# A change to a kernel

A Trainium2 kernel in raw Bass. Each change is traced through the code before it is run; then its result is given, and at the end why.

## The inputs

From the reference program:

~~~python
D_MODEL = 1024
BATCH = 1
SEQ = 128
DEPTH = 2
DEC_BATCH = 1
DEC_SEQ = 512
PAST_LEN = 128
GRID_W = 64
N_HEADS = 8
HEAD_DIM = 64
W_ATT = N_HEADS * HEAD_DIM
NA_ROWS = 8
NA_COLS = 16
NA_SPAN = 2 * NA_COLS
ROPE_BASE = 10000.0
Q_BLOCK = 128
W_CONV = 512
CONV_K = 31
W_POOL = 512
POOL_WINDOWS = (2, 4, 8, 16)
POOL_GROUP = W_POOL // len(POOL_WINDOWS)
W_SGU = 512
SGU_GROUPS = 4
SGU_GROUP_W = W_SGU // SGU_GROUPS
SGU_CHUNK = 128
N_BRANCH = 4
BRANCH_W = 512
N_EXPERTS = 16
EC_CAPACITY = 2
D_EXPERT = 1024
EPS = 1e-6
NEG_INF = -1e30
IN_SIZES = (W_ATT, W_ATT, W_ATT, 2 * W_CONV, W_POOL, W_SGU, W_SGU, N_BRANCH * D_MODEL)
D_IN = sum(IN_SIZES)
IN_SPLITS = tuple(int(s) for s in np.cumsum(IN_SIZES)[:-1])
kernel_name = "hybrid_diffusion_parallel_mixer_step"
_drawn_inputs = setup_inputs
def setup_inputs(seed: int = 0) -> dict:
    key = jax.random.key(seed)
    ks = iter(jax.random.split(key, 40))
    nrm = lambda shape, s: jax.random.normal(next(ks), shape, jnp.float32) * s
    D = D_MODEL
    return {
        'x_prompt': nrm((BATCH, SEQ, D), 1.0),
        'x_sample': nrm((DEC_BATCH, DEC_SEQ, D), 1.0),
        'cache_k': nrm((DEC_BATCH, DEPTH, N_HEADS, PAST_LEN, HEAD_DIM), 1.0),
        'cache_v': nrm((DEC_BATCH, DEPTH, N_HEADS, PAST_LEN, HEAD_DIM), 1.0),
        'c': nrm((DEC_BATCH, D), 1.0),
        'c_ctx': nrm((D,), 1.0),
        'w_ada': nrm((DEPTH, D, 6 * D), 0.5 * D ** -0.5),
        'b_ada': nrm((DEPTH, 6 * D), 0.02),
        'norm1_g': 1.0 + nrm((DEPTH, D), 0.02),
        'w_in': nrm((DEPTH, D, D_IN), D ** -0.5),
        'rpb': nrm((DEPTH, N_HEADS, 2 * NA_ROWS - 1, 2 * NA_COLS - 1), 0.1),
        'conv_w': nrm((DEPTH, CONV_K, W_CONV), CONV_K ** -0.5),
        'conv_b': nrm((DEPTH, W_CONV), 0.02),
        'conv_ln_g': 1.0 + nrm((DEPTH, W_CONV), 0.02),
        'conv_ln_b': nrm((DEPTH, W_CONV), 0.02),
        'pool_w': nrm((DEPTH, len(POOL_WINDOWS), POOL_GROUP, POOL_GROUP), POOL_GROUP ** -0.5),
        'pool_scale': 1.0 + nrm((DEPTH, W_POOL), 0.02),
        'sgu_ln_g': 1.0 + nrm((DEPTH, W_SGU), 0.02),
        'sgu_ln_b': nrm((DEPTH, W_SGU), 0.02),
        'sgu_w': nrm((DEPTH, SGU_GROUPS, SGU_CHUNK, SGU_CHUNK), SGU_CHUNK ** -0.5),
        'sgu_b': 1.0 + nrm((DEPTH, SGU_GROUPS, SGU_CHUNK), 0.02),
        'w_branch': nrm((DEPTH, N_BRANCH, BRANCH_W, D), BRANCH_W ** -0.5),
        'w_out': nrm((DEPTH, D, D), D ** -0.5),
        'norm2_g': 1.0 + nrm((DEPTH, D), 0.02),
        'w_router': nrm((DEPTH, D, N_EXPERTS), D ** -0.5),
        'w1': nrm((DEPTH, N_EXPERTS, D, D_EXPERT), D ** -0.5),
        'w3': nrm((DEPTH, N_EXPERTS, D, D_EXPERT), D ** -0.5),
        'w2': nrm((DEPTH, N_EXPERTS, D_EXPERT, D), D_EXPERT ** -0.5),
        'final_g': 1.0 + nrm((D,), 0.02),
    }
def setup_inputs(seed=0):
    import zlib
    import numpy as np
    out = dict(_drawn_inputs(seed))
    spreads = {}
    factors = {'cache_k': 3.915,
     'cache_v': 3.288,
     'norm1_g': 2.902,
     'rpb': 8.0,
     'conv_b': 7.116,
     'conv_ln_g': 8.0,
     'conv_ln_b': 21.395,
     'pool_scale': 8.0,
     'sgu_ln_g': 8.0,
     'sgu_ln_b': 8.0,
     'sgu_b': 8.0,
     'norm2_g': 6.863,
     'final_g': 7.448}
    for name, (base, spread) in spreads.items():
        noise = np.random.default_rng([zlib.crc32(name.encode()), seed]).standard_normal(out[name].shape)
        drawn = base * np.exp(spread * noise) if base else spread * noise
        out[name] = __import__('jax').numpy.asarray(drawn.astype(out[name].dtype))
    for name, factor in factors.items():
        out[name] = (out[name] * factor).astype(out[name].dtype)
    return out
~~~

## The kernel

This version passes the check below. Parts that the changes do not touch are left out, as marked.

~~~python
from contextlib import ExitStack
import numpy as np
import concourse.bass as bass
from concourse import mybir
F32 = mybir.dt.float32
U32 = mybir.dt.uint32
I32 = mybir.dt.int32
ALU = mybir.AluOpType
ACT = mybir.ActivationFunctionType
AX = mybir.AxisListType.X
P = 128
LAYERS = 2
D = 1024
# ... lines 14 to 17 left out
TT = TOK // P
# ... lines 19 to 30 left out
NE = 16
CAPL, CAPC = 2 * LAT // NE, 2 * CTX // NE
CAP = CAPL + CAPC
# ... lines 34 to 42 left out
ACT_CHUNKS = 2
WIDE = 48
# ... lines 45 to 56 stand in the diff
PROJ = 2 * len(PAIRED)
MIX_ORDER = []
GATE_PAIRS = KC // 2 * 4
HK = KC // 2
for _l in range(LAYERS):
    _order = [("ada", _n) for _n in range(ADA_EARLY[0])] if _l == 0 else []
    for _name in PHASES:
        _n = ada_phase(_l, _name)
        _order += [(_name, 0)] if (_l, _name) != (0, "conv0") else []
        _order += [("ada", _n)] if _n is not None else []
# ... lines 67 to 73 stand in the diff
PAIR_SLOTS = [(2, 0), (2, 0)]
SUM_SLOT = 1
ADA_SLOTS = (0, 1, 2, 0)
# ... lines 77 to 84 stand in the diff
        BLOCK_AT[l][block] = len(SLOT_OF)
    FILL_OF.append(SLOT_OF.count(slot))
    SLOT_OF.append(slot)
for _l in range(LAYERS):
    MIX_AT.append(len(SLOT_OF))
    for _n, _b in enumerate(MIX_ORDER[_l]):
        if _b[0] in PHASE_SLOT:
            _slot = PHASE_SLOT[_b[0]]
        elif _b[0] == "ada":
            _slot = ada_slot(_l, _b[1])
        else:
            _slot = SUM_SLOT if _b[0] == "sums" or _b == ("out", 0) else PAIR_SLOTS[_l][0 if _b[0] == "out" else _b[1] % 2]
        take(_slot, _l, _b)
    for _n, _b in enumerate(NEXT_ADA if _l == 0 else []):
        take(ADA_SLOTS[_n], 1, _b)
# ... lines 100 to 105 stand in the diff
    return k // 2 + 1 if (l, norm) == (0, 0) else 4 + 2 * l + norm
SQUARES = [("in", 0), ("conv", 0), ("mix", 0), ("in", 1), ("conv", 1), ("mix", 1), ("in", 2)]
# ... lines 108 to 130 left out
    at, out = 0, {}
# ... lines 132 to 145 left out
def step_kernel(nc, a):
    with ExitStack() as ctx:
# ... lines 148 to 165 left out
        small = sb("small", 112)
        PS = [ctx.enter_context(nc.psum_tensor(f"ps{i}", [P, 2, 512], F32)) for i in range(4)]
# ... lines 168 to 173 left out
        ones, ident, perm = con("ones", P), con("ident", P), con("perm", P)
        cosT, sinT = con("cos", LAT), con("sin", LAT)
        mod3 = mod[:, :].rearrange("p (c g) -> p c g", g=2)
# ... lines 177 to 185 left out
        vT = br_att
        first_block = region_x[:, 1024:5120]
# ... lines 188 to 193 stand in the diff
        psum_a = region_r[:, 4 * PLEN:5 * PLEN]
        psum_b = region_r[:, 5 * PLEN:6 * PLEN]
# ... lines 196 to 199 left out
        val = region_r[:, 2048:4608].rearrange("p (t c) -> p t c", t=TT)
# ... lines 201 to 265 left out
        index = region_r[0:NE, 1536:1536 + CAP].bitcast(I32)
# ... lines 267 to 286 left out
        S = {n: sem(n) for n in names}
# ... lines 288 to 294 left out
            def link(ins, name=own):
                eng.wait_ge(S[name], inc(ins, name))
# ... lines 297 to 302 left out
        def _(sp):
            def load(n, src):
                s = SLOT_OF[n]
                sp.wait_ge(slot_used[s], FILL_OF[n] + 1)
                sp.dma_start(slots[s][:, 0:src.shape[1]], src).then_inc(slot_loaded[s], 16)
# ... lines 308 to 310 left out
            for slot in range(len(slots)):
                sp.sem_inc(slot_used[slot], 1)
            for l in range(LAYERS):
# ... lines 314 to 319 left out
                def load_expert(n):
                    load(EXP_AT[l] + n, expert_block(n))
                whole = 0
                for n, (name, p) in enumerate(MIX_ORDER[l]):
                    if name == "sums":
                        continue
                    load(MIX_AT[l] + n, a["w_pair"][l, p] if name == "pair" else a[f"w_mix{l}"][whole])
# ... lines 327 to 334 left out
                if l == 0:
                    for n, b in enumerate(NEXT_ADA[:SLOTS]):
                        load(BLOCK_AT[1][b], a["w_ada"][n])
                for n in range(2, EXP_BLOCKS * NE):
                    if SLOT_OF[EXP_AT[l] + n] == SLOTS + 2:
                        need("ctx_out_done", 2)
                    load_expert(n)
# ... lines 342 to 347 stand in the diff
            sp.wait_ge(stored, 16 * KC)
            sp.wait_ge(kv_stored, 2 * 16 * LAYERS)
        @block.tensor
        def _(pe):
            pending = []
            def mm(*args, **kw):
# ... lines 354 to 365 left out
            def over_partitions(ps, total, ranges, done):
                for b, t0, t1 in ranges:
                    last = (pe.matmul if b else mm)(ps[:, b, 0:t1 - t0], ones, total[:, t0:t1], start=True, stop=True)
                last.then_inc(done, 1)
            def norm_sum(key):
                if key[0] == "mix":
                    pe.wait_ge(S["square_used"], ADD_AT[key] + KC - 1)
                    mm(PS[2][:, 0, :], ones, rstd[:, 0:LAT], start=True, stop=True).then_inc(S["norm_sum"], 1)
# ... lines 374 to 379 left out
                for step, (name, n, k) in enumerate((("sq_dve", 1, 5), ("sq_act", 3, 2), ("sq_pool", 1, 1), ("sq_sum", 1, 7))):
                    need(name, n)
                    for b, t0, t1 in columns("half"):
                        last = (pe.matmul if step else mm)(PS[1][:, b, 0:t1 - t0], ones, x_sq[:, k, t0:t1], start=step == 0, stop=step == 3)
# ... lines 384 to 388 left out
            def layer(l):
                need = needs(pe, l)
                block_at = BLOCK_AT[l]
# ... lines 392 to 395 left out
                def tile_slot():
                    n = tile[0]
                    tile[0] += 1
# ... lines 399 to 405 stand in the diff
                def project(w, m, split):
                    ps = tile_slot()
                    for k in range(KC):
                        if tile[0] == 1:
                            h_chunk("in", l, k)
                        for b, t0, t1 in columns(split):
                            args = dict(start=k == 0, stop=k == KC - 1)
# ... lines 413 to 422 stand in the diff
                            ps[32 * g:32 * (g + 1), 0, :], cond[:, 2 * k:2 * k + 32], w[:, k, :], start=k < 4,
                            stop=k >= 4, tile_position=(0, 32 * g))
                    last.then_inc(S["ada_rows"], 1)
                    read(BLOCK_AT[l]["ada", n])
                def ada_turn(l, n, ps, row):
                    pe.wait_ge(S["ada_row_in"], ADA_BLOCKS * l + n + 1)
# ... lines 429 to 439 stand in the diff
                    def quarter(n, m):
                        for k in (2 * n, 2 * n + 1):
                            if m == 0:
                                h_chunk("in", 0, k)
                            for b, t0, t1 in columns("group"):
                                last = mm(tiles[m][:, b, 0:t1 - t0], first_w[:, k, m * P:(m + 1) * P], h[:, k, t0:t1],
# ... lines 446 to 448 left out
                    def first_turn(n):
                        if n:
                            pe.wait_ge(S["ada_part_in"], n)
                        ada_turn(0, n, PS[3], ada_row)
                    pe.wait_ge(start_in, 16)
                    norm_sum(("in", 0))
                    ada_rows(0, 0, PS[3])
                    first_turn(0)
                    pe.wait_ge(first_in, 16)
                    for n in range(4):
                        quarter(n, 0)
                        if n < 3:
                            ada_rows(0, n + 1, PS[3])
                        quarter(n, 1)
# ... lines 463 to 468 stand in the diff
                        project(w, m, "group")
                    if m == 2:
                        ada_ps = tile_slot()
                        ada_beside_rows("conv0", ada_ps)
                ada_beside_turn("conv0", ada_ps)
                if l:
                    read(block_at["conv0", 0])
                w = weights(block_at["conv1", 0])
                for m in range(4):
                    project(w, m, "group")
                    if m == 1:
                        ada_ps = tile_slot()
                        ada_beside_rows("conv1", ada_ps)
                    if m == 2:
                        ada_beside_turn("conv1", ada_ps)
                read(block_at["conv1", 0])
                sums = block_at["sums", 0]
                left, right = slice(0, HALF), slice(HALF, TOK)
                def gate_step(bank, w, src, start):
                    for k in range(HK):
                        ins = (pe.matmul if k == HK - 1 else mm)(
# ... lines 490 to 492 left out
                def proj_pair(q, in_mid=None, in_late=None):
# ... lines 494 to 502 left out
                    else:
                        pe.wait_ge(S["ada_part_in"], ADA_BLOCKS * l + ADA_EARLY[l] + 2)
# ... lines 505 to 539 left out
                for q, phase in ((0, "pool"), (2, "u")):
                    proj_pair(q)
                    if phase == "pool":
                        need("conv_sig", 2 * BC)
                    ada_beside_rows(phase, PS[2])
                    proj_pair(q + 1, lambda: ada_beside_turn(phase, PS[2]))
                    read(block_at[phase, 0])
                w = weights(block_at["v", 0])
                for t in range(TT):
# ... lines 549 to 555 stand in the diff
                    last.then_inc(S["tile_done"], 1)
                    if t == 1:
                        ada_beside_rows("v", PS[3])
# ... lines 559 to 565 stand in the diff
                    conv_sum("conv_mean")
                def conv_variance():
# ... lines 568 to 585 left out
                def turn_values():
                    need("v_in", 2 * PAIRS)
                    for t in range(TT):
# ... lines 589 to 592 left out
                        for m in range(PAIRS):
                            last = pe.transpose(PS[3][:, t % 2, m * P:(m + 1) * P], vT[:, m, t * P:(t + 1) * P], ident)
# ... lines 595 to 635 left out
                def scores(u):
# ... lines 637 to 639 left out
                    else:
                        need("cache_in", 32)
                        need("sgu_ready", BC)
                        pe.wait_ge(S["ada_part_in"], ADA_BLOCKS * (l + 1))
# ... lines 644 to 828 left out
                def next_ada(*steps):
                    for step, n in steps:
# ... lines 831 to 834 left out
                        else:
                            pe.wait_ge(S["ada_part_in"], ADA_BLOCKS * (l + 1) + n)
# ... lines 837 to 851 left out
                def context_sum():
                    need("ctx_squared", 2)
                    for k in range(KC):
                        last = (mm if k < KC - 1 else pe.matmul)(
                            PS[2][:, 1, 0:CTX], ones, ctx_sq[:, k, :], start=k == 0, stop=k == KC - 1)
                    last.then_inc(S["ctx_norm_sum"], 1)
                def turn_tokens(first, rows, n, done):
                    for t in (range(LAT // P) if first else (LAT // P,)):
                        last = pe.transpose(PS[2][0:n, t // 4, (t % 4) * P:(t % 4 + 1) * P], rows(t), ident)
# ... lines 861 to 881 left out
                y_ps = PS[1][:, 0, 0:HC]
# ... lines 883 to 889 stand in the diff
                def expert_block(n, turns, ps, moving, done):
                    w = weights(EXP_AT[l] + n, turns)
                    for m in range(4):
                        for k in range(KC):
                            for at in range(0, P, WCOLS):
                                z = (m, k, at) == (3, KC - 1, P - WCOLS)
                                ins = (pe.matmul if z else mm)(
# ... lines 897 to 922 left out
                for b in range(LAST_BLOCKS):
# ... lines 924 to 930 stand in the diff
                layer(l)
        @block.scalar
        def _(sc):
# ... lines 934 to 946 left out
            def modulate(l, norm, chunks=range(KC)):
                at = KC * NORM_AT["mix" if norm else "in", l]
                for k in chunks:
                    sc.wait_ge(S["mod_ready"], mods(l, norm, k))
                    sc.wait_ge(S["xr_ready"], at + k + 1)
                    if k < ACT_CHUNKS:
                        sc.activation(h[:, k, LAT:TOK], h[:, k, LAT:TOK], ACT.Identity, scale=msc[:, norm, k, 1:2],
                                      bias=mod3[:, 24 * norm + k, 1:2])
                    sc.activation(h[:, k, 0:LAT], h[:, k, 0:LAT], ACT.Identity, scale=msc[:, norm, k, 0:1],
                                  bias=mod3[:, 24 * norm + k, 0:1]).then_inc(S["h_ready"], 1)
            def ada_rows_in(l, n, ps, row):
                sc.wait_ge(S["ada_rows"], ADA_BLOCKS * l + n + 1)
                sc.activation(row[:, n % 2, :], ps[:, 0, :], ACT.Copy).then_inc(S["ada_row_in"], 1)
            def ada_parts_in(l, n, ps):
                sc.wait_ge(S["ada_turned"], ADA_BLOCKS * l + n + 1)
                if l or n:
                    sc.wait_ge(S["mod_sum"], ADA_BLOCKS * l + n)
                sc.activation(ada_part, ps[:, 1, :].rearrange("p (m g c) -> p m g c", m=4, g=4)[:, :, :, 0:2],
                              ACT.Copy).then_inc(S["ada_part_in"], 1)
            def layer(l):
                need = needs(sc, l)
                def tile_of(phase, m):
# ... lines 969 to 977 stand in the diff
                        .then_inc(S["gate_copy"], 1)
# ... lines 979 to 997 left out
                if l == 0:
# ... lines 999 to 1002 left out
                    ada_rows_in(0, 0, PS[3], ada_row)
                    ada_parts_in(0, 0, PS[3])
                    for n in range(4):
                        modulate(0, 0, (2 * n, 2 * n + 1))
                        if n < 3:
                            ada_rows_in(0, n + 1, PS[3], ada_row)
                            ada_parts_in(0, n + 1, PS[3])
# ... lines 1010 to 1029 left out
                for q in (0, 1):
                    proj_in(q, (lambda: ada_parts_beside("pool", PS[2])) if q % 2 else None)
                    for m in range(2):
                        g, out = 2 * q + m, proj_tile(q, m)
                        sc.activation(zp[:, g, PPAD:PPAD + LAT], out[:, 0:LAT], ACT.Copy).then_inc(S["pool_in"], 1)
                        sc.activation(zp[:, g, PCTX:PCTX + CTX], out[:, LAT:TOK], ACT.Copy).then_inc(S["pool_in"], 1)
# ... lines 1036 to 1074 left out
                def by_group(q, m, dst, ctx_dst, scale, name):
                    out = proj_tile(q, m)
                    sc.activation(group_major(dst), in_rows(out[:, 0:LAT]), ACT.Copy, scale=scale).then_inc(S[name], 1)
                    sc.activation(ctx_dst, out[:, LAT:TOK], ACT.Copy, scale=scale).then_inc(S[name], 1)
# ... lines 1079 to 1130 left out
                def copy_turned(u, hb):
# ... lines 1132 to 1135 left out
                    if hb == 0:
                        sc.activation(sig[:, TOK:TOK + n * P], PS[2][:, 1, 0:n * P], ACT.Copy).then_inc(S["pt_ready"], 1)
# ... lines 1138 to 1141 left out
                    sc.activation(sq[:, 896:896 + n * P], PS[2][:, 1, 0:n * P], ACT.Copy).then_inc(S["pt_ready"], 1)
# ... lines 1143 to 1167 left out
                for p in range(GATE_PAIRS):
# ... lines 1169 to 1202 left out
                    if p == 0:
                        need("v_tok", TT)
                        sc.dma_start(a["new_v"][l], val[:, 4, :]).then_inc(kv_stored, 16)
# ... lines 1206 to 1213 left out
                def logit_rows_in(part):
                    need("logits", part)
                    b, t0, t1 = ((0, 0, LAT), (1, LAT, TOK))[part - 1]
                    sc.activation(logit_flat[:, t0:t1], PS[3][:, b, 0:t1 - t0], ACT.Copy).then_inc(S["logit_rows"], 1)
# ... lines 1218 to 1230 left out
                for k in range(KC):
                    sc.wait_ge(S["mod_ready"], mods(l, 1, k))
                    sc.wait_ge(S["xr_ready"], KC * NORM_AT["mix", l] + k + 1)
                    sc.activation(h[:, k, 0:LAT], h[:, k, 0:LAT], ACT.Identity, scale=msc[:, 1, k, 0:1],
                                  bias=mod3[:, 24 + k, 0:1]).then_inc(S["h_ready"], 1)
# ... lines 1236 to 1242 left out
                for k in range(4):
                    sc.activation(h[:, k, LAT:TOK], h[:, k, LAT:TOK], ACT.Identity, scale=msc[:, 1, k, 1:2],
                                  bias=mod3[:, 24 + k, 1:2]).then_inc(S["hc_act"], 1)
                next_ada(("rows", 0))
                logit_rows_in(2)
                if l + 1 < LAYERS:
# ... lines 1249 to 1253 left out
                take_slots(nc, sc, mybir.EngineType.Activation, index, 0, h, xs, CAPL, CAPL + 5).then_inc(S["xs_first"], 1)
# ... lines 1255 to 1259 left out
                def next_slots(e, c0, c1):
                    if e < NE:
                        return take_slots(nc, sc, mybir.EngineType.Activation, index, e, h, xs_next, c0, c1)
# ... lines 1263 to 1266 left out
                for e in range(1, NE):
                    if e < NE - 1:
                        need("xs_ready", e)
                        next_slots(e + 1, 0, CAP // 2)
                    silu(2 * e)
# ... lines 1272 to 1281 stand in the diff
        def _(v):
            link, inc = linker(v, "dve_step")
# ... lines 1284 to 1299 left out
            def first_modulation(n):
                v.wait_ge(S["mod_sum"], n + 1)
                for at in (2 * n, KC + 2 * n):
                    link(v.tensor_tensor(mod3[:, at:at + 2, :], mod3[:, at:at + 2, :],
                                         par("b_ada", 48)[:, at:at + 2].unsqueeze(2).broadcast_to([P, 2, 2]), ALU.add))
                link(v.scalar_tensor_tensor(msc[:, 0, 2 * n:2 * n + 2, :], mod3[:, KC + 2 * n:KC + 2 * n + 2, :], 1.0,
# ... lines 1306 to 1312 stand in the diff
                link(v.scalar_tensor_tensor(msc[:, norm], mod3[:, 24 * norm + 8:24 * norm + 16, :], 1.0,
                                            par(g, KC).unsqueeze(2).broadcast_to([P, KC, 2]), ALU.add, ALU.mult),
                     "mod_ready")
# ... lines 1316 to 1321 stand in the diff
                    normalised(0, 2)
# ... lines 1323 to 1342 left out
                def conv_input(c):
# ... lines 1344 to 1346 left out
                    ps, yp = PS[TILES.index(tile) % 3], ypad[:, c, :]
# ... lines 1348 to 1433 left out
                for t in range(TT):
                    need("v_turned", t + 1)
                    v.tensor_copy(val[:, t, :], PS[3][:, t % 2, :]).then_inc(S["v_tok"], 1)
# ... lines 1437 to 1631 left out
                take_slots(nc, v, mybir.EngineType.DVE, index, 0, h, xs, CAPL + 5, CAPL + 11).then_inc(S["xs_first"], 1)
                v.tensor_tensor(gates_laid, best.unsqueeze(1).broadcast_to([NE, NE, CAP]),
                                ident[0:NE, 0:NE].unsqueeze(2).broadcast_to([NE, NE, CAP]), ALU.mult).then_inc(S["gates_laid"], 1)
# ... lines 1635 to 1653 left out
                v.sem_inc(S["y_copied"], 1)
                for i in range(HALVES):
# ... lines 1656 to 1668 left out
                    if i == HALVES - 2 and l + 1 < LAYERS:
# ... lines 1670 to 1673 left out
                add_slots(nc, v, mybir.EngineType.DVE, index, NE - 2, x, y_gated, HELPED, CAP).then_inc(S["y_helped"], 1)
                copy_y(HALVES - 2)
                copy_y(HALVES - 1)
                need("y_scaled", HALVES)
                need("y_added", NE - 1)
# ... lines 1679 to 1684 stand in the diff
                link(v.tensor_tensor(x_sq[:, 7, :], x_sq[:, 7, :], x_sq[:, 6, :], ALU.add))
                need("sq_act", 4)
# ... lines 1687 to 1689 left out
                if l + 1 < LAYERS:
                    normalise(("in", l + 1), 4 * l + 5)
            for l in range(LAYERS):
                layer(l)
            inverse_root(("in", LAYERS), 4 * LAYERS + 1)
# ... lines 1695 to 1698 left out
        def _(g):
            link, inc = linker(g, "pool_step")
            def ada_sum(l, n, raw):
                g.wait_ge(S["ada_part_in"], ADA_BLOCKS * l + n + 1)
                link(g.tensor_tensor(ada_part[:, :, 0:2, :], ada_part[:, :, 0:2, :], ada_part[:, :, 2:4, :], ALU.add),
                     "ada_half")
                if n < 4:
                    at, by_pair = raw[:, 0:2 * KC, :].rearrange("p (s c) g -> p s c g", s=2)[:, :, 2 * n:2 * n + 2, :], \
                        ada_part.rearrange("p (s c) h g -> p s c h g", s=2)
                    g.tensor_tensor(at, by_pair[:, :, :, 0, :], by_pair[:, :, :, 1, :], ALU.add).then_inc(S["mod_sum"], 1)
                    return
                g.tensor_tensor(raw[:, 4 * n:4 * n + 4, :], ada_part[:, :, 0, :], ada_part[:, :, 1, :],
                                ALU.add).then_inc(S["mod_sum"], 1)
            def modulate_context(l, norm, chunks=range(KC)):
                at = KC * NORM_AT["mix" if norm else "in", l]
                for k in chunks:
                    if k < ACT_CHUNKS:
                        continue
                    g.wait_ge(S["mod_ready"], mods(l, norm, k))
                    g.wait_ge(S["xr_ready"], at + k + 1)
                    g.tensor_scalar(h[:, k, LAT:TOK], h[:, k, LAT:TOK], msc[:, norm, k, 1:2],
                                    mod3[:, 24 * norm + k, 1:2], ALU.mult, ALU.add).then_inc(S["hc_ready"], 1)
            def layer(l):
# ... lines 1722 to 1730 stand in the diff
                    modulate_context(l, 0)
                at_sums = BLOCK_AT[l]["sums", 0]
# ... lines 1733 to 1741 left out
                g.sem_inc(slot_loaded[SUM_SLOT], 16)
                def weight_sums(q):
                    if q < PROJ:
                        at, w, (sum1, sum2, sum4) = proj_block(l, q), proj_weights(l, q), proj_sums
                    else:
                        at, w, (sum1, sum2, sum4) = BLOCK_AT[l]["pair", q - PROJ], pair_weights(l, q - PROJ)[0], w_sums[l]
# ... lines 1748 to 1765 left out
                def pool_chunk(c):
# ... lines 1767 to 1778 left out
                    for e, (at, apart) in enumerate(((0, PCTX - PPAD), (LAT - 8, PCTX - PPAD - LAT + CTX))):
# ... lines 1780 to 1782 left out
                    n = PLEN - 2 * PPAD
# ... lines 1784 to 1816 stand in the diff
                    low, high = branch_in[n][:, 0:BK, :], branch_in[n][:, BK:BC, :]
                    def free(step):
# ... lines 1819 to 1849 left out
                for p in range(1, GATE_PAIRS):
# ... lines 1851 to 1853 left out
                    if p in (3, 6, 8):
                        head = 2 * (3, 6, 8).index(p) + 2
                        build_bias(head)
                        build_bias(head + 1)
                for k in range(4, KC):
                    g.wait_ge(S["mod_ready"], mods(l, 1, k))
                    need("xc_norm", 1)
                    g.tensor_scalar(h[:, k, LAT:TOK], h[:, k, LAT:TOK], msc[:, 1, k, 1:2],
                                    mod3[:, 24 + k, 1:2], ALU.mult, ALU.add).then_inc(S["hc_pool"], 1)
# ... lines 1863 to 1869 stand in the diff
                def add_rows(e):
# ... lines 1871 to 1877 left out
                    ins = add_slots(nc, g, mybir.EngineType.Pool, index, e, x, y_gated, 0, slots_here)
# ... lines 1879 to 1884 left out
            for l in range(LAYERS):
                layer(l)
def slot_columns(nc, which, index, e, c0, c1):
    for c in range(c0, c1, 8):
        n = min(8, c1 - c)
        _, at = nc.values_load_multi_w_load_instructions(
            index[e:e + 1, c:c + n], engines=(which,), min_val=0, max_val=TOK - 1,
# ... lines 1892 to 1894 left out
def add_slots(nc, eng, which, index, e, x, y_gated, c0, c1):
    for c, token in slot_columns(nc, which, index, e, c0, c1):
        last = eng.tensor_tensor(x[:, :, token], x[:, :, token], y_gated[e % 2][:, :, c:c + 1], ALU.add)
    return last
def take_slots(nc, eng, which, index, e, h, into, c0, c1):
    for c, token in slot_columns(nc, which, index, e, c0, c1):
        if which == mybir.EngineType.Activation:
            last = eng.activation(into[:, :, c:c + 1], h[:, :, token], ACT.Copy)
# ... lines 1903 to 1917 left out
def _constants():
# ... lines 1919 to 1947 left out
    for name, value in (("cos", np.tile(cos, (2, 1))), ("sin", np.tile(sin, (2, 1))), ("ident", np.eye(P)),
                        ("ones", np.ones((P, P))), ("perm", perm), ("mask", mask.reshape(P, -1)),
                        ("edge", np.broadcast_to(edge.reshape(1, -1), (P, 64)))):
# ... lines 1951 to 1958 left out
def _columns(v):
    return np.swapaxes(v.reshape(*v.shape[:-1], -1, P), -1, -2)
def kernel(**inputs):
    import concourse.bacc as bacc
    from concourse.bass_utils import run_bass_kernel_spmd as run
    i = {k: np.asarray(v) for k, v in inputs.items()}
    L = LAYERS
    tokens = np.concatenate([i["x_sample"][0], i["x_prompt"][0]], 0)
# ... lines 1967 to 1969 left out
    w_ada = i["w_ada"]
    first_two = w_ada[:, :, 0:2 * D].reshape(L, D, 2, 4, D // 4).transpose(0, 1, 3, 2, 4).reshape(L, D, 2 * D)
    ada, into = _blocks(np.concatenate([first_two, w_ada[:, :, 2 * D:]], -1)), _blocks(np.concatenate(parts, -1))
    at = {name: n for n, name in enumerate(PHASES)}
    gates = _blocks(w_in[:, :, 4096:], 2 * P).reshape(L, 4, 4, P, 2048)
    branches = np.stack([_blocks(i["w_branch"][:, n], 2 * P) for n in range(4)], 1)
    w_pair = np.concatenate([gates, branches], -1)[:, list(GATE_ORDER)].reshape(L, GATE_PAIRS, P, 3072)
    outs = _blocks(i["w_out"])
    def weight_block(l, name, n):
        if name in at:
# ... lines 1980 to 1986 stand in the diff
    w_exp = w_exp.reshape(L, HALVES + 2, 3, P, 4096)
    w_first, w_last = w_exp[:, 0:2, 0:2].reshape(L, FIRST_BLOCKS, P, 4096), w_exp[:, HALVES:, 2]
    w_exp = w_exp[:, 2:HALVES]
    params = np.zeros((L, P, NPAR), np.float32)
    row = lambda v: np.broadcast_to(v.reshape(L, 1, -1), (L, P, v[0].size))
# ... lines 1992 to 2003 left out
    wide = np.zeros((L, HEADS, 15, 31 + 2 * 24), np.float32)
    wide[..., 24:55] = i["rpb"]
    q = np.arange(P)
    qrow, qcol = (q // 8) % 8, (q // 64) * 8 + q % 8
    at_row = np.arange(ROWS)[None, :] - qrow[:, None] + 7
    at_col = np.arange(WIDE)[None, :] - 16 - qcol[:, None] + 15 + 24
    bias = wide[:, :, at_row[:, :, None], at_col[:, None, :]]
    arrays = {
        "x0": tokens.T.reshape(KC, P, TOK).transpose(1, 0, 2).reshape(P, -1),
        "cond": np.concatenate([np.stack([i["c"][0], i["c_ctx"]], -1).reshape(KC, P, 2).transpose(1, 0, 2)
                                .reshape(P, -1), np.zeros((P, 30), np.float32)], 1),
        "consts": consts, "params": params, "bias": bias,
        "w_conv0": weight_block(0, "conv0", 0), "w_mix0": w_mix[0], "w_mix1": w_mix[1], "w_ada": w_ada, "w_pair": w_pair, "w_exp": w_exp, "w_first": w_first, "w_last": w_last,
# ... lines 2017 to 2032 left out
~~~

## The check

Each version is built for the chip and then run in the instruction-level simulator with its race detector on. The run must end, and the outputs must be finite and agree with the reference within bounds. A version can fail by a data race, a semaphore race, a deadlock, NaN or inf, wrong values, a read of memory that it has not written, or a refusal by the build. The simulator fills memory that was never written with NaN and refuses most reads of bytes that still belong to an earlier tile. The race detector takes semaphore waits and drains, with what follows from them, as order. Queue order serves between TensorE's matmuls and transposes, except in the row-tile case below; on another engine it does not order a compute instruction's write after an earlier compute instruction's read, whatever the distance. It also counts as data races, when nothing orders them, two engines on one PSUM bank and 32-partition quadrant, reads included; two matmuls from different row tiles of one tiling mode into one bank and quadrant; and two Pool instructions in which different Q7 cores both read or both write the same 16 partitions, the cores being counted from each operand's start partition. A wait on an engine's compute instruction covers its earlier compute instructions. Most reads of SBUF or PSUM bytes last written under another tensor's name are refused, padding included.

## Change 1, to the kernel above

~~~diff
--- before.py
+++ after.py
@@ -45,12 +45,15 @@
 WCOLS = 64
 PIECE = 16384
 ADA_BLOCKS = 12
-ADA_EARLY = (4, 4)
+ADA_FIRST = 4
+ADA_EARLY = (4, 9)
 PHASES = ("conv0", "conv1", "pool", "u", "v", "q", "k", "val")
 GATE_ORDER = (2, 3, 1, 0)
 def ada_phase(l, phase):
     n = ADA_EARLY[l] + PHASES.index(phase)
     return n if n < ADA_BLOCKS else None
+def ada_before(l, phase):
+    return ADA_BLOCKS * l + min(ADA_EARLY[l] + PHASES.index(phase), ADA_BLOCKS)
 TILES = [("conv0", 0), ("conv0", 1), ("conv0", 2), ("ada", 4), ("conv0", 3), ("conv1", 0), ("conv1", 1), ("ada", 5),
          ("conv1", 2), ("conv1", 3)]
 PAIRED = ("pool", "u", "q", "k", "val")
@@ -67,7 +70,9 @@
     _order.insert(ADA_EARLY[0] if _l == 0 else 0, ("sums", 0))
     _order += [("pair", _p) for _p in range(GATE_PAIRS)]
     MIX_ORDER.append(_order + [("out", 0), ("out", 1)])
-NEXT_ADA = [("ada", _n) for _n in range(ADA_EARLY[1])]
+NEXT_ADA = [("ada", _n) for _n in range(ADA_FIRST)]
+TAIL_ADA = [("ada", _n) for _n in (5, 6, 4, 7, 8)]
+TAIL_SLOTS = (3, 4, 5, 1, 0)
 EXP_BLOCKS = 6
 FIRST_BLOCKS, LOOP_BLOCKS, LAST_BLOCKS = 4, 3 * (HALVES - 2), 2
 SLOT_OF, FILL_OF, MIX_AT, EXP_AT, BLOCK_AT = [], [], [], [], [{}, {}]
@@ -77,8 +82,10 @@
 EXP_SLOTS = [(3, 4, 5, 1, 2, 0), (3, 4, 0, 1, 5, 2)]
 PHASE_SLOT = dict(conv0=2, conv1=0, pool=2, u=0, v=2, q=0, k=2, val=0)
 def ada_slot(l, n):
-    if n < ADA_EARLY[0]:
+    if n < ADA_FIRST:
         return n % SLOTS
+    if l:
+        return {9: 0, 10: 2, 11: 0}[n]
     return 2 if (l, n) == (0, 4) else {5: 2, 6: 0, 7: 2, 8: 0, 9: 2, 10: 0, 11: 2}.get(n, 0)
 def take(slot, l=None, block=None):
     if block:
@@ -100,6 +107,8 @@
     EXP_AT.append(len(SLOT_OF))
     for _n in range(EXP_BLOCKS * NE):
         take(EXP_SLOTS[_l][_n % EXP_BLOCKS])
+    for _s, _b in zip(TAIL_SLOTS, TAIL_ADA if _l == 0 else []):
+        take(_s, 1, _b)
 def tile_count(phase, m):
     return m + 1 + {"conv0": 0, "conv1": 4, "v": 8}[phase]
 def mods(l, norm, k):
@@ -188,6 +197,9 @@
         ada_row = region_x[:, 0:1024].rearrange("p (b n) -> p b n", b=2)
         ada_row_next = region_r[:, 6016:7040].rearrange("p (b n) -> p b n", b=2)
         mod_next = sig[:, 0:96].rearrange("p (c g) -> p c g", g=2)
+        group_sum = small[:, 68:70]
+        def ada_summed(n):
+            return (PS[0][:, 0, :] if n % 2 else PS[2][:, 1, :])[:, 8 * (n - ADA_FIRST):8 * (n - ADA_FIRST + 1)].rearrange("p (m g) -> p m g", g=2)
         ada_part = small[:, 80:112].rearrange("p (m g c) -> p m g c", m=4, g=4)
         zp = region_r[:, 0:4 * PLEN].rearrange("p (c t) -> p c t", c=BC)
         zp_flat = region_r[:, 0:4 * PLEN]
@@ -342,6 +354,8 @@
                     if (l, n) == (0, 2):
                         for at, b in enumerate(NEXT_ADA[SLOTS:], SLOTS):
                             load(BLOCK_AT[1][b], a["w_ada"][at])
+                for at, b in enumerate(TAIL_ADA if l == 0 else [], ADA_FIRST):
+                    load(BLOCK_AT[1][b], a["w_ada"][at])
             for k in range(KC):
                 sp.wait_ge(out_ready, k + 1)
                 sp.dma_start(a["y"][:, k, :], h[:, k, :]).then_inc(stored, 16)
@@ -399,7 +413,7 @@
                     if n >= 3:
                         name, m = TILES[n - 3]
                         if name == "ada":
-                            pe.wait_ge(S["ada_part_in"], ADA_BLOCKS * l + m + 1)
+                            pe.wait_ge(S["ada_part_in"], ADA_BLOCKS * l + ADA_EARLY[l] + m - 3)
                         else:
                             need(*evacuated(name, m))
                     return PS[n % 3]
@@ -413,10 +427,10 @@
                             at = (ps[:, b, 0:t1 - t0], w[:, k, m * P:(m + 1) * P], h[:, k, t0:t1])
                             last = (pe.matmul if (k, b) == (KC - 1, 1) else mm)(*at, **args)
                     last.then_inc(S["tile_done"], 1)
-                def ada_rows(l, n, ps):
+                def ada_rows(l, n, ps, copied="ada_part_in"):
                     w = weights(BLOCK_AT[l]["ada", n])
                     if n >= 2:
-                        pe.wait_ge(S["ada_part_in"], ADA_BLOCKS * l + n - 1)
+                        pe.wait_ge(S[copied], ADA_BLOCKS * l + n - 1)
                     for k in range(KC):
                         g = k % 4
                         last = (pe.matmul if k == KC - 1 else mm)(
@@ -429,11 +443,19 @@
                     for m in range(4):
                         last = pe.transpose(ps[:, 1, m * P:(m + 1) * P], row[:, n % 2, m * P:(m + 1) * P], ident)
                     last.then_inc(S["ada_turned"], 1)
+                def ada_group_sums(l, n):
+                    pe.wait_ge(S["ada_row_in"], ADA_BLOCKS * l + n + 1)
+                    for m in range(4):
+                        last = (mm if m < 3 else pe.matmul)(ada_summed(n)[:, m, :], ada_row_next[:, n % 2, m * P:(m + 1) * P], group_sum,
+                                         start=True, stop=True)
+                    last.then_inc(S["ada_turned"], 1)
                 def ada_beside_rows(phase, ps):
-                    pe.wait_ge(S["ada_part_in"], ADA_BLOCKS * l + ada_phase(l, phase))
-                    ada_rows(l, ada_phase(l, phase), ps)
+                    if ada_phase(l, phase) is not None:
+                        pe.wait_ge(S["ada_part_in"], ada_before(l, phase))
+                        ada_rows(l, ada_phase(l, phase), ps)
                 def ada_beside_turn(phase, ps):
-                    ada_turn(l, ada_phase(l, phase), ps, ada_row)
+                    if ada_phase(l, phase) is not None:
+                        ada_turn(l, ada_phase(l, phase), ps, ada_row)
                 if l == 0:
                     tiles = [tile_slot() for _ in range(3)]
                     first_w = first_block.rearrange("p (k n) -> p k n", k=KC)
@@ -463,6 +485,8 @@
                         if n < 3:
                             first_turn(n + 1)
                         quarter(n, 2)
+                if l:
+                    pe.wait_ge(S["ada_part_in"], ADA_BLOCKS * l + ADA_EARLY[l])
                 w = first_w if l == 0 else weights(block_at["conv0", 0])
                 for m in range(4):
                     if l or m == 3:
@@ -549,7 +573,7 @@
                     if t >= 2:
                         need("zv_ready", t - 1)
                     else:
-                        pe.wait_ge(S["ada_part_in"], ADA_BLOCKS * l + ada_phase(l, "v"))
+                        pe.wait_ge(S["ada_part_in"], ada_before(l, "v"))
                     for k in range(KC):
                         last = (pe.matmul if k == KC - 1 else mm)(
                             PS[2][:, t % 2, :], h[:, k, t * P:(t + 1) * P], w[:, k, :], start=k == 0, stop=k == KC - 1)
@@ -559,7 +583,7 @@
                     if t == 2:
                         ada_beside_turn("v", PS[3])
                 read(block_at["v", 0])
-                pe.wait_ge(S["ada_part_in"], ADA_BLOCKS * l + ada_phase(l, "v") + 1)
+                pe.wait_ge(S["ada_part_in"], ada_before(l, "q"))
                 def conv_average():
                     need("conv_summed", 1)
                     need("pool_ready", 2 * BC)
@@ -883,7 +907,7 @@
                 def spread_gates():
                     need("gates_laid", 1)
                     if l + 1 < LAYERS:
-                        pe.wait_ge(S["ada_part_in"], ADA_BLOCKS * (l + 1) + ADA_EARLY[l + 1])
+                        pe.wait_ge(S["ada_part_in"], ADA_BLOCKS * (l + 1) + ADA_FIRST)
                     for ps, e, n in GATE_BANKS:
                         last = pe.matmul(ps, ones[0:NE, :], sq[0:NE, e * CAP:(e + n) * CAP], start=True, stop=True)
                     last.then_inc(S["gates_wide"], 1)
@@ -924,7 +948,19 @@
                     need("y_copied", HALVES - 1 + b)
                     need("act_ready", HALVES)
                     expert_block(FIRST_BLOCKS + LOOP_BLOCKS + b, 0, y_ps, act, "y_done")
+                def tail_rows(*blocks):
+                    for n in blocks if l + 1 < LAYERS else ():
+                        ada_rows(l + 1, n, PS[2 + n % 2], "ada_row_in")
+                def tail_sums(*blocks):
+                    for n in blocks if l + 1 < LAYERS else ():
+                        ada_group_sums(l + 1, n)
+                tail_rows(4, 5)
+                tail_sums(4)
+                tail_rows(6)
+                tail_sums(5, 6)
                 norm_sum(("in", l + 1))
+                tail_rows(7, 8)
+                tail_sums(7, 8)
                 assert not pending
             pe.wait_ge(cond_ready, 1)
             for l in range(LAYERS):
@@ -969,9 +1005,11 @@
                     need("tile_done", tile_count(phase, m))
                     return PS[2][:, m % 2, :] if phase == "v" else PS[TILES.index((phase, m)) % 3]
                 def ada_rows_beside(phase, ps):
-                    ada_rows_in(l, ada_phase(l, phase), ps, ada_row)
+                    if ada_phase(l, phase) is not None:
+                        ada_rows_in(l, ada_phase(l, phase), ps, ada_row)
                 def ada_parts_beside(phase, ps):
-                    ada_parts_in(l, ada_phase(l, phase), ps)
+                    if ada_phase(l, phase) is not None:
+                        ada_parts_in(l, ada_phase(l, phase), ps)
                 def proj_copy(q, step, bank, m, half):
                     need("gate_step", 7 * q + step)
                     sc.activation(tile_out[m][:, half * HALF:(half + 1) * HALF], bank[:, 0:HALF], ACT.Copy)\
@@ -1272,10 +1310,26 @@
                     if e < NE - 1:
                         next_slots(e + 1, CAP // 2, CAP).then_inc(S["xs_parked"], 1)
                     silu(2 * e + 1)
+                def tail_rows_in(*blocks):
+                    for n in blocks if l + 1 < LAYERS else ():
+                        ada_rows_in(l + 1, n, PS[2 + n % 2], ada_row_next)
+                def tail_sums_in(*blocks):
+                    for n in blocks if l + 1 < LAYERS else ():
+                        at = ADA_BLOCKS * (l + 1) + n + 1
+                        sc.wait_ge(S["ada_turned"], at)
+                        sc.activation(mod3[:, 4 * n:4 * n + 4, :], ada_summed(n), ACT.Copy).then_inc(S["ada_part_in"], 1)
+                        sc.wait_ge(S["ada_part_in"], at)
+                        sc.sem_inc(S["mod_sum"], 1)
+                tail_rows_in(4, 5)
+                tail_sums_in(4)
+                tail_rows_in(6)
+                tail_sums_in(5, 6)
                 need("x_ready", 2)
                 for k in range(5):
                     sc.activation(x_sq[:, k, :], x[:, k, :], ACT.Square).then_inc(S["sq_act"], 1)
                 root(3 * l + 4, rstd[:, 0:TOK])
+                tail_rows_in(7, 8)
+                tail_sums_in(7, 8)
             for l in range(LAYERS):
                 layer(l)
         @block.vector
@@ -1306,7 +1360,7 @@
                                             par("g1", KC)[:, 2 * n:2 * n + 2].unsqueeze(2).broadcast_to([P, 2, 2]),
                                             ALU.add, ALU.mult), "mod_ready")
             def modulation(l, norm, g, raw):
-                n0, n1 = (0, 4 * ADA_EARLY[l]) if norm == 0 else (4 * ADA_EARLY[l], 48)
+                n0, n1 = (0, 4 * ADA_FIRST) if norm == 0 else (4 * ADA_FIRST, 48)
                 v.wait_ge(S["mod_sum"], ADA_BLOCKS * l + n1 // 4)
                 link(v.tensor_tensor(mod3[:, n0:n1, :], raw[:, n0:n1, :],
                                      par("b_ada", 48)[:, n0:n1].unsqueeze(2).broadcast_to([P, n1 - n0, 2]), ALU.add))
@@ -1316,6 +1370,8 @@
             def layer(l):
                 need = needs(v, l)
                 if l == 0:
+                    v.wait_ge(start_in, 16)
+                    link(v.tensor_reduce(group_sum, ident.rearrange("p (g j) -> p j g", g=4)[:, 0:2, :], AX, ALU.add))
                     for k in range(1, KC):
                         add_square(("in", 0), k, TOK)
                     inverse_root(("in", 0), 1)
@@ -1679,6 +1735,8 @@
                 need("y_helped", 1)
                 add_slots(nc, v, mybir.EngineType.DVE, index, NE - 1, x, y_gated, CAP // 2, CAP).then_inc(S["x_ready"], 1)
                 need("x_ready", 2)
+                if l + 1 < LAYERS:
+                    v.wait_ge(S["ada_rows"], ADA_BLOCKS * (l + 1) + 5)
                 for k in (5, 6, 7):
                     v.tensor_tensor(x_sq[:, k, :], x[:, k, :], x[:, k, :], ALU.mult).then_inc(S["sq_dve"], 1)
                 need("sq_dve", 3)
@@ -1722,9 +1780,10 @@
                 need = needs(g, l)
                 if l:
                     g.wait_ge(S["x_ready"], l * PER_LAYER["x_ready"])
+                    g.wait_ge(S["ada_rows"], ADA_BLOCKS * l + 7)
                 link(g.memset(ypad, 0.0))
                 g.memset(zp, 0.0).then_inc(S["pads_zero"], 1)
-                for n in range(ADA_EARLY[0] if l == 0 else 0):
+                for n in range(ADA_FIRST if l == 0 else 0):
                     ada_sum(l, n, mod3)
                     modulate_context(0, 0, (2 * n, 2 * n + 1))
                 if l:
@@ -1784,33 +1843,36 @@
                     link(g.tensor_scalar(src[:, off:off + n], src[:, off:off + n], 1.0 / w, None, ALU.mult))
                     link(g.tensor_tensor(zp[:, c, PPAD:PPAD + n], src[:, off:off + n], zp[:, c, PPAD:PPAD + n],
                                          ALU.subtract), "pool_d")
-                ada_sum(l, 4, mod3)
-                ada_sum(l, 5, mod3)
+                def ada_beside_sum(phase):
+                    if ada_phase(l, phase) is not None:
+                        ada_sum(l, ada_phase(l, phase), mod3)
+                ada_beside_sum("conv0")
+                ada_beside_sum("conv1")
                 weight_sums(0)
                 weight_sums(1)
                 g.wait_ge(consts_in, 16)
                 pool_chunk(0)
                 weight_sums(2)
-                ada_sum(l, 6, mod3)
+                ada_beside_sum("pool")
                 pool_chunk(1)
                 weight_sums(3)
                 pool_chunk(2)
-                ada_sum(l, 7, mod3)
+                ada_beside_sum("u")
                 pool_chunk(3)
-                ada_sum(l, 8, mod3)
+                ada_beside_sum("v")
                 weight_sums(4)
                 need("tile_done", 13)
                 need("h_sum", 4)
                 g.tensor_tensor(h_low[:, :, right], h_high[:, :, right], h_low[:, :, right], ALU.subtract)\
                     .then_inc(S["h_third"], 1)
                 weight_sums(5)
-                ada_sum(l, 9, mod3)
+                ada_beside_sum("q")
                 weight_sums(6)
                 weight_sums(7)
-                ada_sum(l, 10, mod3)
+                ada_beside_sum("k")
                 weight_sums(8)
                 weight_sums(9)
-                ada_sum(l, 11, mod3)
+                ada_beside_sum("val")
                 def branch_terms(p):
                     n, old = GATE_ORDER[p // 4], 7 * (p - 4)
                     need(*{0: ("o_ready", 2 * PAIRS), 1: ("conv_ready", BC), 3: ("sgu_ready", BC)}[n])
@@ -1863,7 +1925,7 @@
                 for r in range(CAPL // 8):
                     need("index_ready", r + 1)
                     last = take_slots(nc, g, mybir.EngineType.Pool, index, 0, h, xs, 8 * r, 8 * r + 8)
-                    if l + 1 < LAYERS and r % 2 and r // 2 < ADA_EARLY[l + 1]:
+                    if l + 1 < LAYERS and r % 2 and r // 2 < ADA_FIRST:
                         ada_sum(l + 1, r // 2, mod_next)
                 need("index_ready", 9)
                 take_slots(nc, g, mybir.EngineType.Pool, index, 0, h, xs, CAPL + 11, CAP).then_inc(S["xs_first"], 1)
@@ -1980,7 +2042,7 @@
             return into[l, at[name]]
         return {"ada": ada, "out": outs}[name][l, n]
     w_mix = [np.stack([weight_block(l, *b) for b in MIX_ORDER[l] if b[0] not in ("sums", "pair")]) for l in range(L)]
-    w_ada = np.stack([weight_block(1, *b) for b in NEXT_ADA])
+    w_ada = np.stack([weight_block(1, *b) for b in NEXT_ADA + TAIL_ADA])
     w1, w3, w2 = (_blocks(i[name]) for name in ("w1", "w3", "w2"))
     zero = np.zeros_like(w2[:, :1])
     w_exp = np.stack([np.concatenate([w1, zero], 1), np.concatenate([w3, zero], 1), np.concatenate([zero, w2], 1)], 3)
~~~

### Trace

1. The hunks in order.
 - Constants: `ADA_FIRST = 4`, `ADA_EARLY = (4, 9)`, new `ada_before`.
 - `NEXT_ADA` keeps 0..3. New `TAIL_ADA` 5,6,4,7,8 goes to slots 3,4,5,1,0. `ada_slot` and the `take` order change.
 - New views: `group_sum = small[:, 68:70]` and `ada_summed(n)`, in PS[0] bank 0 (odd n) or PS[2] bank 1 (even n).
 - SP: five extra loads after layer 0's experts.
 - PE: tile wait, `copied` argument, `ada_group_sums`, None guards, a layer-1 wait, changed v waits, tail rows and sums.
 - ACT: None guards; tail copies into `ada_row_next` and `mod3`; `mod_sum` by `sem_inc`.
 - DVE: modulation split, `group_sum` reduce, wait on `ada_rows`.
 - Pool: wait on `ada_rows`, guarded sums, `ADA_FIRST`.
 - Host: `w_ada` stacks nine blocks.

2. Do block indices and slots agree? `load(BLOCK_AT[1][b], a["w_ada"][at])` with `enumerate(TAIL_ADA, ADA_FIRST)` gives 4..8, matching `NEXT_ADA + TAIL_ADA`. Tail blocks are taken after layer 0's experts and before layer 1's mix, the same order in which SP loads. Fill counts follow from `FILL_OF`.

3. Can the tail loads deadlock? Expert blocks 90..95 sit in slots 3,4,5,1,2,0. `pending` and `assert not pending` suggest that a later `mm` delivers a `read`; the body of `mm` is left out. Block 92 (slot 5) is then freed during block 93, so ada 4 can arrive before its rows. Slot 0 is freed by the first `mm` of row 4, and only row 8 needs it. The SP order 5,6,4,7,8 holds back nothing that it depends on. The last `tail_sums(7, 8)` contains three `mm` calls per block, so `pending` ends empty.

4. Layer 1's mix order: conv0 (slot 2), ada 9 (0), conv1 (0), ada 10 (2), pool (2), ada 11 (0), u (0), v (2). PE reads conv0, rows 9, conv1, rows 10, pool, rows 11, u. Each reuse of a slot follows its reader. `sums` is in slot 1 behind ada 7, whose read is flushed by row 8. No cycle.

5. Is the new sum the same arithmetic? Rows for group g lie at partitions 32g and 32g+1. `ident.rearrange("p (g j) -> p j g", g=4)[:, 0:2, :]` summed over g puts 1 at p = 32g+j in column j. The matmul contracts the row tile's 128 partitions with it: out[m', j] = the sum over g. The other 30 rows per group were written from `cond[:, 2*k:2*k+32]` (46 columns exist, so finite) and meet zeros. The output is 128 partitions by 2 columns, legal, and `stop` accompanies `start`. By the Trainium skill's PSUM page `first_mm` clears bits, not data, so eight columns beside earlier sums survive.

6. Is `group_sum` written in time? DVE writes it at its start after `start_in`, the semaphore PE waits on before its first transpose with `ident`. PE reads it at the end of layer 0, long after later DVE increments it has waited on. Other uses of `small` are left out.

7. PSUM rows: n=4 in PS[2] bank 0, n=5 in PS[3] bank 0, n=6 in PS[2], 7 in PS[3], 8 in PS[2]. `ada_rows(..., "ada_row_in")` waits 12+n-1: n=6 waits 17, which is row 4 copied; n=7 waits 18; n=8 waits 19. Every reuse is closed.

8. Could `sums(6)` write PS[2] bank 1 while ACT still reads `ada_summed(4)` there? `sums(6)` waits `ada_row_in` 19, the row 6 copy. ACT issues that after `tail_sums_in(4)`, which holds `sc.wait_ge(S["ada_part_in"], at)`. Ordered. For PS[0] bank 0, `sums(7)` waits 20, after ACT's sums 5 and 6. Then `sums(8)` waits 21, also behind them. The first write to PS[0] follows `need("act_ready", HALVES)`, after the last expert inputs are evacuated.

9. Row buffer parity: ACT's row 6 overwrites half 0 after `ada_turned` 17 (sum 4 read it). Row 7 overwrites half 1 after sum 5, row 8 half 0 after sum 6. What else occupies `region_r[:, 6016:7040]` during the experts stands in left-out lines.

10. Does the `mod_sum` change race? Pool makes 13..16 for layer 1 before its final `xs_first`, so before the experts. ACT makes 17..21 after PE's tail, which follows `act_ready`; DVE's wait for 16 sits at `i == HALVES - 2`, ahead of the last half. Then `ada_parts_in` for n=9 waits 21 before Pool can make 22. Values are produced in one order.

11. Does ACT's write of `mod3[:, 16:36]` meet an old reader? Layer 0's norm-1 context modulation reads 24..31 on ACT and Pool before the experts; expert work orders them. Chunks 40..47 are not written in the tail. `modulation(1, 1)` waits 24 and starts at 4*ADA_FIRST = 16, so bias is added once.

12. Aliases of slots 3..5: ACT's squares k=0..4 follow its waits to `ada_rows` 19. DVE's k=5..7 wait 17, row 4, slot 5. Pool's memsets wait 19, rows 5 and 6. These agree with `x_sq` tail chunks over slot 5 and `ypad` over slots 3 or 4, but the placement is left out. The DVE wait cannot hang: row 4 depends on no square.

13. Layer 1 entry: PE waits `ada_part_in` 21 before conv0's PS[0..2], so ACT has read every sum. The tile wait is 12+9+m-3 = 22 for label 4, the parts of 9. `proj_pair` waits 12+9+2 = 23, the parts of 10.

14. Removed waits: u, v, q, k and val lose their ada work in layer 1. v waits `ada_before(1, "v")` = 24, the parts of block 11 in PS[2]; the wait after v is 24 too. `scores` waits 24. Whether unseen q/k/val code relied on the ordering of removed copies cannot be read.

15. Gates: `spread_gates` still waits 16. If `GATE_BANKS` lay in bank 0 of PS[2]/PS[3] and were read late, row 4 or 5 would collide. `y_copied` and `y_scaled` are separate counts; the lines are left out.

16. Weighing: no printed line gives a certain fault. The riskiest access is sum 6 in PS[2] bank 1 beside ACT's reading of sum 4, closed by `pe.wait_ge(S["ada_row_in"], ADA_BLOCKS * l + n + 1)`. The remaining risk is a data race through an unseen alias or gate bank. The forecast is a pass.

Verdict before the run: it passes the check (chance of passing: 70 in 100).

### Result

The version passed the check. It also gave the right result on a Trainium2 chip.

## Why change 1 passed

A near version failed with a data race:

~~~text
PsumBankConflict: PSUM bank conflict (core 0): Activation READ(ps2) and the earlier PE WRITE(ps2) both use PSUM bank 5, partitions 0-31, and nothing orders them: the earlier instruction is PE instruction #8035 and engine Activation is only synchronized with PE instructions through #8024.
Prior Instruction I-4145 :  PE Matmult out=[dt.float32@ps2_set+524:[[1024, 128], [1, 2]]] in=[dt.float32@small_set+68:[[112, 128], [1, 2]], dt.float32@region_r_set+6784:[[7168, 128], [1, 128]]] start_tensor_calc=True stop_tensor_calc=True tile_size=(128, 128) tile_position=(0, 0) 
[cut]
~~~

From that version to this one:

~~~diff
--- before.py
+++ after.py
@@ -200,5 +200,5 @@
         group_sum = small[:, 68:70]
         def ada_summed(n):
-            return PS[2][:, 1, 8 * (n - ADA_FIRST):8 * (n - ADA_FIRST + 1)].rearrange("p (m g) -> p m g", g=2)
+            return (PS[0][:, 0, :] if n % 2 else PS[2][:, 1, :])[:, 8 * (n - ADA_FIRST):8 * (n - ADA_FIRST + 1)].rearrange("p (m g) -> p m g", g=2)
         ada_part = small[:, 80:112].rearrange("p (m g c) -> p m g c", m=4, g=4)
         zp = region_r[:, 0:4 * PLEN].rearrange("p (c t) -> p c t", c=BC)
~~~

The place most easily broken is the pair of reads and sums that overlap in the tail. ACT runs `tail_rows_in(4, 5)` before `tail_sums_in(4)`, so `ada_row_in` can reach 18 while ACT has yet to copy sum 4. PE's sum 5 waits only for that 18, so it may run beside that copy.

The near version put every sum in `PS[2][:, 1, ...]`. Its message shows the write at `ps2_set+524`: 512 is bank 1, the remaining 12 is block 5 (8) plus m = 2 (4). The input `region_r_set+6784` is 6016 + 512 + 256, the odd row half, m = 2. Activation was synchronized through PE #8024. Counting back from #8035 over three matmuls of sum 5 and eight of row 6, #8024 is the last matmul of sum 4, so the reader is very likely ACT's copy of sum 4.

The rule is the check's: two engines on one PSUM bank and quadrant need an order, even for different columns. The PSUM page of the Trainium skill states the same collision.

The line that holds is `(PS[0][:, 0, :] if n % 2 else PS[2][:, 1, :])`. Consecutive blocks use different banks. Sum 6 waits 19, issued by ACT after its sum 4 copy; sum 7 waits 20, after its sums 5 and 6.

The trace in hindsight. The forecast was right. Step 8 decided it: it tested reuse of each bank two blocks apart, and its waits of 19, 20 and 21 recount correctly. It did not say why sum 5 needs another bank than sum 4, whose copy ACT may still owe when `ada_row_in` is 18; the odd/even choice closes that, and step 16 named the wait for sum 6 instead.

Steps 3, 6, 9, 10, 12, 14 and 15 leaned in part on left-out lines: delivery through `pending`, other uses of `small` and `region_r`, DVE's wait at `i == HALVES - 2`, the placement of `x_sq` and `ypad`, and `GATE_BANKS`. The simulator pass settles those doubts for the check; the chip run showed only a right result.

To carry over. When small results of successive blocks are packed into one PSUM bank, check for each block that the wait before its matmul covers the other engine's read of the previous block, since disjoint columns of one bank and quadrant still collide.
